# A change to a kernel

A Trainium2 kernel in raw Bass for eight cores. Each change is traced through the code before it is run; then its result is given, and at the end why.

## The inputs

From the reference program:

~~~python
D_MODEL = 1024
BATCH = 1
SEQ = 512
DEPTH = 1
N_MIXERS = 3
HEAD_DIM = 64
N_HEADS = D_MODEL // HEAD_DIM
Q_DIM = N_HEADS * HEAD_DIM
Q_BLOCK = 128
ALIBI_MAX = 8.0
NORM_EPS = 1e-6
NEG_BIG = -1e30
FORCE_SCORE = 1e4
NSA_KV_HEADS = 4
NSA_GROUP = N_HEADS // NSA_KV_HEADS
NSA_KV_DIM = NSA_KV_HEADS * HEAD_DIM
CMP_BLOCK = 32
CMP_STRIDE = 16
CMP_HIDDEN = 256
SEL_BLOCK = 64
N_SELECT = 16
NSA_WINDOW = 512
NSA_IN = Q_DIM + 6 * NSA_KV_DIM + 3 * N_HEADS
SWA_KV_HEADS = 2
SWA_GROUP = N_HEADS // SWA_KV_HEADS
SWA_KV_DIM = SWA_KV_HEADS * HEAD_DIM
SWA_WINDOW = 128
SWA_IN = Q_DIM + 2 * SWA_KV_DIM
FOX_HEADS = N_HEADS
FOX_IN = 3 * Q_DIM + FOX_HEADS
D_FF = 2816
CONV_WIDTH = 3
N_NSA_LAYERS = (DEPTH - 0 + N_MIXERS - 1) // N_MIXERS
N_SWA_LAYERS = (DEPTH - 1 + N_MIXERS - 1) // N_MIXERS
N_FOX_LAYERS = (DEPTH - 2 + N_MIXERS - 1) // N_MIXERS
kernel_name = 'hybrid_nsa_swa_fox_convglu'
_drawn_inputs = setup_inputs
def setup_inputs(seed: int = 0) -> dict:
    key = jax.random.key(seed)
    k = jax.random.split(key, 20)
    def dense(kk, shape, fan_in):
        return jax.random.normal(kk, shape, jnp.float32) * fan_in ** -0.5
    def gain(kk, shape):
        return 1.0 + 0.05 * jax.random.normal(kk, shape, jnp.float32)
    return {
        'x': jax.random.normal(k[0], (BATCH, SEQ, D_MODEL), jnp.float32),
        'attn_norm': gain(k[1], (DEPTH, D_MODEL)),
        'mlp_norm': gain(k[2], (DEPTH, D_MODEL)),
        'final_norm': gain(k[3], (D_MODEL,)),
        'nsa_w_in': dense(k[4], (N_NSA_LAYERS, D_MODEL, NSA_IN), D_MODEL),
        'nsa_cmp_pos': 0.1 * jax.random.normal(k[5], (N_NSA_LAYERS, 2, CMP_BLOCK, HEAD_DIM), jnp.float32),
        'nsa_cmp_w1': dense(k[6], (N_NSA_LAYERS, 2, CMP_BLOCK * HEAD_DIM, CMP_HIDDEN), CMP_BLOCK * HEAD_DIM),
        'nsa_cmp_w2': dense(k[7], (N_NSA_LAYERS, 2, CMP_HIDDEN, HEAD_DIM), CMP_HIDDEN),
        'nsa_w_out': dense(k[8], (N_NSA_LAYERS, Q_DIM, D_MODEL), Q_DIM),
        'swa_w_in': dense(k[9], (N_SWA_LAYERS, D_MODEL, SWA_IN), D_MODEL),
        'swa_sinks': 0.5 * jax.random.normal(k[10], (N_SWA_LAYERS, N_HEADS), jnp.float32),
        'swa_w_out': dense(k[11], (N_SWA_LAYERS, Q_DIM, D_MODEL), Q_DIM),
        'fox_w_in': dense(k[12], (N_FOX_LAYERS, D_MODEL, FOX_IN), D_MODEL),
        'fox_f_bias': jax.random.uniform(k[13], (N_FOX_LAYERS, FOX_HEADS), jnp.float32, minval=2.0, maxval=5.0),
        'fox_w_out': dense(k[14], (N_FOX_LAYERS, Q_DIM, D_MODEL), Q_DIM),
        'mlp_w_up': dense(k[15], (DEPTH, D_MODEL, 2 * D_FF), D_MODEL),
        'mlp_conv_w': dense(k[16], (DEPTH, CONV_WIDTH, 2 * D_FF), CONV_WIDTH),
        'mlp_conv_b': 0.02 * jax.random.normal(k[17], (DEPTH, 2 * D_FF), jnp.float32),
        'mlp_w_down': dense(k[18], (DEPTH, D_FF, D_MODEL), D_FF),
    }
def setup_inputs(seed=0):
    import zlib
    import numpy as np
    out = dict(_drawn_inputs(seed))
    spreads = {}
    factors = {'mlp_conv_b': 4.121}
    for name, (base, spread) in spreads.items():
        noise = np.random.default_rng([zlib.crc32(name.encode()), seed]).standard_normal(out[name].shape)
        drawn = base * np.exp(spread * noise) if base else spread * noise
        out[name] = __import__('jax').numpy.asarray(drawn.astype(out[name].dtype))
    for name, factor in factors.items():
        out[name] = (out[name] * factor).astype(out[name].dtype)
    return out
~~~

## The kernel

This version passes the check below. Parts that the changes do not touch are left out, as marked.

~~~python
from contextlib import ExitStack
import numpy as np
import concourse.bass as bass
from concourse import mybir
F32 = mybir.dt.float32
F32R = mybir.dt.float32r
ALU = mybir.AluOpType
ACT = mybir.ActivationFunctionType
AX = mybir.AxisListType.X
CORES = 8
P = 128
T = 512
D = 1024
KT = D // P
TB = T // P
HD = 64
HEADS = D // HD
GROUPS = 4
R = HEADS // GROUPS
KV = GROUPS * HD
COL_KC, COL_VC, COL_KS, COL_VS, COL_KW, COL_VW, COL_GATE = (D + n * KV for n in range(7))
GATES = 3 * HEADS
CMP, STRIDE = 32, 16
NC = T // STRIDE
TP = T + CMP // 2
CJ = CMP * HD // P
HID = 256
HH = HID // P
FF = 2816
FT = FF // P
TAPS = 3
EPS = 1e-6
SCALE = HD ** -0.5
MASKED = 1e32
GELU_C = 0.7978845608028654
OWN = T // CORES
HALO = TAPS - 1
Q = OWN + HALO
Q0 = T - Q
PAIRS = GROUPS // 2
TILES = GROUPS * R * OWN // P
UNITS = TILES + 1
HROWS = HEADS * HALO
GQ = R * Q
BRANCHES = 2
N_KCVC = 0
N_Q = N_KCVC + GROUPS
N_KS = N_Q + KT
N_KW = N_KS + PAIRS
N_V = N_KW + PAIRS
N_W1 = N_V + 4
N_OUT = N_W1 + 2 * CJ // 4
N_UP = N_OUT + KT
N_DOWN = N_UP + 2 * FT
N_END = N_DOWN + FT
SPLIT = [n for n in range(N_W1) if not N_Q <= n < N_KS]
WHOLE = [n for n in range(N_END) if n not in SPLIT]
CHUNK = 4
CHUNK_BLOCKS = [CHUNK] * (FT // CHUNK) + [FT % CHUNK]
CHUNKS = len(CHUNK_BLOCKS)
SIDES = 2
DH, DQ = D // 2, D // 4
HTOK = 32
SPAIRS = 2 * PAIRS * BRANCHES
PROBS = 2 * SPAIRS + 1
BROWS = BRANCHES * HROWS
BIASES = 4
DVE_CHUNK = 3
DVE_TILES = {0: (0, 3), 1: (3, 6), 2: (6, 8)}
WARM = 18
HALO_PLACE = SPAIRS
T_ORDER = list(range(SPAIRS)) + [PROBS - 1] + list(range(SPAIRS, PROBS - 1)) + list(range(PROBS, PROBS + 3))
COPIES_ACT, COPIES_DVE = (PROBS + 3) // 2 + 1, (PROBS + 3) // 2 + GROUPS - 1
W1_PLACES = [1, 3, 5, 8, 10, 13, 14, 15]
RING = 10
SPLIT_RING = 3
LATE_C2, LATE_PARTS, LATE_KEYS, LATE_FIRST, LATE_LAST, LATE_HALF = 4, 2 * SPLIT_RING, 4, 4, 1, 2
LATE_EARLY = LATE_C2 + LATE_PARTS + LATE_KEYS + LATE_FIRST + LATE_HALF
LATE = LATE_EARLY + LATE_LAST + LATE_HALF
def chunk_tiles(c):
    return CHUNK_BLOCKS[c] * SIDES
def up_tile(c, k):
    w = CHUNK_BLOCKS[c] * P * SIDES
    return N_UP + sum(CHUNK_BLOCKS[:c]) * SIDES + k * w // D, k * w % D
N_HALO = up_tile(DVE_CHUNK, 0)[0]
def last_up_tile(c):
    return up_tile(c, KT - 1)[0]
def convs(c):
    return SIDES * sum(CHUNK_BLOCKS[:c + 1])
V_AGAIN, V_MGAIN = 0, KT
V_POS = 2 * KT
V_TAP = V_POS + 2 * CJ
V_CB = V_TAP + TAPS * 2 * FT
V_END = V_CB + 2 * FT
C_DIST, C_DISTH = 0, T
C_BC = 2 * T
C_SLOPE = C_BC + UNITS * NC
C_VALID = C_SLOPE + UNITS
C_HALO = C_VALID + UNITS
C_HEAD = C_HALO + 1
C_END = C_HEAD + HEADS
def tile_places():
    table = [(n % RING, n - RING if n >= RING else None) for n in range(N_W1 + RING)]
    free = [(RING + s, None) for s in range(LATE_EARLY)] + [(table[n][0], n) for n in range(N_W1, N_OUT)]
    free += [(RING + s, None) for s in range(LATE_EARLY, LATE)]
    for n in range(N_END - len(table)):
        if n >= len(free):
            used = N_OUT + n - (LATE + N_OUT - N_W1)
            free.append((table[used][0], used))
        table.append(free[n])
    return table
PLACES = tile_places()
def slot_of(n):
    return PLACES[n]
def fills(n):
    s, before = slot_of(n)
    return 1 if before is None else 1 + fills(before)
def split_index(n):
    return SPLIT.index(n)
def unit_of(n):
    p, r = divmod(n, 4)
    return p // 2, p % 2, r // 2, r % 2
def build(nc):
    x_d = nc.dram_tensor("xT", [KT, P, T], F32, kind="ExternalInput").ap()
    xq_d = nc.dram_tensor("x_own", [P, DH], F32, kind="ExternalInput").ap()
    xh_d = nc.dram_tensor("x_halo", [P, DQ], F32, kind="ExternalInput").ap()
    w_d = nc.dram_tensor("weights", [N_END, P, D], F32, kind="ExternalInput").ap()
    vec_d = nc.dram_tensor("vectors", [P, V_END], F32, kind="ExternalInput").ap()
    tab_d = nc.dram_tensor("positions", [P, C_END], F32, kind="ExternalInput").ap()
    wg_d = nc.dram_tensor("w_gate", [P, KT, GATES], F32, kind="ExternalInput").ap()
    w2k_d = nc.dram_tensor("w2_k", [P, HH, P], F32, kind="ExternalInput").ap()
    w2v_d = nc.dram_tensor("w2_v", [P, HH, HD], F32, kind="ExternalInput").ap()
    fg_d = nc.dram_tensor("final_gain", [P, DH], F32, kind="ExternalInput").ap()
    out_d = nc.dram_tensor("out", [P, DH], F32, kind="ExternalOutput").ap()
    with ExitStack() as ctx:
        place = [(nc.sbuf_base + 31) // 32 * 32]
        def size(shape):
            n = 4
            for s in shape[1:]:
                n *= s
            return (n + 31) // 32 * 32
        def at(off, name, shape, dt=F32):
            assert off + size(shape) <= nc.sbuf_usable_end, (name, off)
            return nc.alloc_sbuf_tensor_at(name, shape, dt, offset=off)
        def sb(name, shape, dt=F32):
            off = place[0]
            place[0] = off + size(shape)
            return at(off, name, shape, dt)
        def sem(name):
            return ctx.enter_context(nc.semaphore(name))
# ... lines 151 to 153 left out
        x1, x1h = sb("x1", [P, DH]), sb("x1h", [P, DQ])
# ... lines 155 to 158 left out
        sumsq, meansq, rstd_tok = sb("sumsq", [P, TB + 6]), sb("meansq", [P, TB + 5]), sb("rstd_tok", [P, TB + 5])
# ... lines 160 to 176 left out
        xT = at(off, "xT_s", [P, KT, T])
# ... lines 178 to 183 left out
        result, sq1 = at(off + 3 * size([P, KT, Q]), "result", [P, DH]), at(off + 3 * size([P, KT, Q]) + DH * 4, "sq1", [P, DH])
# ... lines 185 to 191 left out
        sq = at(off, "sq", [P, KT, T])
# ... lines 193 to 200 left out
        after = [off]
        def late_sb(name, shape, dt=F32):
            after[0] += size(shape)
            assert after[0] <= off + size([P, BRANCHES, TB, GROUPS, GQ])
            return at(after[0] - size(shape), name, shape, dt)
        aT = late_sb("aT", [P, FT, OWN])
# ... lines 207 to 209 left out
        fgain = late_sb("fgain", [P, DH])
# ... lines 211 to 214 left out
        slots = [sb(f"slot{s}", [P, D]) for s in range(RING)]
# ... lines 216 to 220 left out
        bank = [ctx.enter_context(nc.psum_tensor(f"bank{n}", [P, 512], F32)) for n in range(8)]
        sc, tr = bank[4:6], bank[6:8]
# ... lines 223 to 226 left out
        own_in, fgain_in = sem("own_in"), sem("fgain_in")
        const_ready, mean_done, rstd_done = sem("const_ready"), sem("mean_done"), sem("rstd_done")
        blk_done, bias_done, p_scaled = sem("blk_done"), sem("bias_done"), sem("p_scaled")
        sq_done, sq_added = sem("sq_done"), sem("sq_added")
        conv0, u_factor_done = sem("conv0"), sem("u_factor_done")
        own_out, rows_made, rows_ready, uh_copied, uhT_done = sem("own_out"), sem("rows_made"), sem("rows_ready"), sem("uh_copied"), sem("uhT_done")
        hT_h_done, wh_done, hq_done = sem("hT_h_done"), sem("wh_done"), sem("hq_done")
        row_done, q_copied, gate_copied = sem("row_done"), sem("q_copied"), sem("gate_copied")
        q_done, gate_tanh, exp_done, gel_tanh = sem("q_done"), sem("gate_tanh"), sem("exp_done"), sem("gel_tanh")
        v_done, pt_act, g_tanh, c_exp = sem("v_done"), sem("pt_act"), sem("g_tanh"), sem("c_exp")
        c2_shifted = sem("c2_shifted")
        x1_squared, halo_mult, halo_summed = sem("x1_squared"), sem("halo_mult"), sem("halo_summed")
        uT_done, a_high, y_copied, x2_squared = sem("uT_done"), sem("a_high"), sem("y_copied"), sem("x2_squared")
        dve_low, hT_done, diag_step, diag_done = sem("dve_low"), sem("hT_done"), sem("diag_step"), sem("diag_done")
        c2_done, k_done = sem("c2_done"), sem("k_done")
        gate_step, gates_done, masked = sem("gate_step"), sem("gates_done"), sem("masked")
        gel_copied, gel_step, gel_done, cmp_done = sem("gel_copied"), sem("gel_step"), sem("gel_done"), sem("cmp_done")
        gel_turned, gelT_done = sem("gel_turned"), sem("gelT_done")
        recip_done, rs_done, pt_dve = sem("recip_done"), sem("rs_done"), sem("pt_dve")
        c_step, c_shifted, c_scaled = sem("c_step"), sem("c_shifted"), sem("c_scaled")
        oT_even, oT_odd, x1_done, hT2_done = sem("oT_even"), sem("oT_odd"), sem("x1_done"), sem("hT2_done")
        u_copied, conv1, conv_done, silu_done = sem("u_copied"), sem("conv1"), sem("conv_done"), sem("silu_done")
        act_done, aT_done, y_added, x2_done, out_done = (
            sem("act_done"), sem("aT_done"), sem("y_added"), sem("x2_done"), sem("out_done"))
        ms_ready, row_ready, v_ready = sem("ms_ready"), sem("row_ready"), sem("v_ready")
        split_used, whole = sem("split_tiles_used"), sem("whole_tiles_used")
        gate_ready, gates_ready, qT_ready = sem("gate_ready"), sem("gates_ready"), sem("qT_ready")
        scores_ready, cmp_ready, tr_ready, o_ready = sem("scores_ready"), sem("cmp_ready"), sem("tr_ready"), sem("o_ready")
        comp_ready = sem("comp_ready")
        hT2_ready, uT_ready = sem("hT2_ready"), sem("uT_ready")
        block = ctx.enter_context(nc.Block())
        def wait_tile(eng, n):
            eng.wait_ge(slot_in[slot_of(n)[0]], 16 * fills(n))
        def wait_low(eng, i):
            eng.wait_ge(dve_low, i + 1)
        def wait_used(eng, n):
            if n in SPLIT:
                eng.wait_ge(split_used, split_index(n) + 1)
            else:
                eng.wait_ge(whole, WHOLE.index(n) + 1)
        def rows(unit):
            return slice(0, HROWS) if unit == TILES else slice(0, P)
        def halo_cols(g):
            return slice(g * R * HALO, (g + 1) * R * HALO)
        def half(g):
            return slice(HD * (g % 2), HD * (g % 2) + HD)
        def channel(c, side, b):
            return side * FT + CHUNK * c + b
        def slope(unit, r):
            return tab[r, C_SLOPE + unit:C_SLOPE + unit + 1]
        def score_rows(n):
            return slice(0, BROWS) if n == PROBS - 1 else slice(0, P)
        def bank_t(n):
            return (sc[0], sc[1], tr[0], tr[1])[n % 4]
        def score_bank(n):
            return (tr[0], tr[1], sc[0], sc[1])[n % 4]
        def pt_unit(eng, copy, place_, done):
# ... lines 284 to 288 left out
            elif n == PROBS - 1:
                src = src[:, 0:TB * BROWS].rearrange("p (k b g c) -> p b k g c", k=TB, b=BRANCHES, g=GROUPS)
                for b in range(BRANCHES):
                    copy(pt[:, b, :, :, R * OWN:GQ], src[:, b]).then_inc(done, 1)
            elif n < PROBS + 2:
                i = n - PROBS
                copy(pc_T[:, i * P:i * P + P], src[:, 0:P]).then_inc(done, 1)
            else:
                for g in range(GROUPS):
                    r = slice(NC * g, NC * g + NC)
                    copy(pc_T[r, R * OWN:GQ], src[r, halo_cols(g)]).then_inc(done, 1)
        def o_copy(g, copy, done):
            js, src = slice(R * (g // 2), R * (g // 2) + R), bank[g // 2][half(g), :]
            copy(oT[half(g), js, HALO:Q], src[:, 0:R * OWN].rearrange("p (j t) -> p j t", t=OWN)).then_inc(done, 1)
            copy(oT[half(g), js, 0:HALO], src[:, R * OWN:GQ].rearrange("p (j t) -> p j t", t=HALO)).then_inc(done, 1)
        @block.sync
        def _(sp):
            def x_block(k):
                sp.dma_start(xT[:, k, :], x_d[k]).then_inc(x_in[k], 16)
            sp.dma_start(slots[0][:, 0:DH], w_d[0, :, 0:DH]).then_inc(first_in, 16)
            x_block(0)
            sp.dma_start(slots[0][:, DH:D], w_d[0, :, DH:D]).then_inc(slot_in[0], 16)
            x_block(1)
            for n in range(1, N_END):
                s, before = slot_of(n)
                if 2 <= n <= KT // 2:
                    sp.wait_ge(x_in[2 * n - 3], 16)
                if before in SPLIT:
                    wait_low(sp, split_index(before))
                elif before is not None:
                    wait_used(sp, before)
                    if N_HALO <= before < N_HALO + KT:
                        sp.wait_ge(halo_mult, HALO * (before - N_HALO + 1))
                elif s == RING:
                    sp.wait_ge(blk_done, 4 * GROUPS)
                elif s == RING + LATE_C2:
                    wait_used(sp, N_V + 3)
                elif s == RING + LATE_C2 + LATE_PARTS:
                    sp.wait_ge(masked, PROBS)
                elif s == RING + LATE_C2 + LATE_PARTS + LATE_KEYS:
                    sp.wait_ge(tr_ready, SPAIRS)
                elif s == RING + LATE_EARLY - LATE_HALF:
                    wait_used(sp, N_W1 + 3)
                elif s == RING + LATE_EARLY:
                    sp.wait_ge(tr_ready, PROBS)
                elif s == RING + LATE_EARLY + LATE_LAST:
                    wait_used(sp, N_OUT - 1)
                sp.dma_start(slots[s][:, :], w_d[n]).then_inc(slot_in[s], 16)
                if n < KT // 2:
                    x_block(2 * n)
                    x_block(2 * n + 1)
                if n == N_V:
                    sp.dma_start(x1[:, :], xq_d).then_inc(own_in, 16)
                    sp.dma_start(x1h[:, :], xh_d).then_inc(own_in, 16)
                if n == N_DOWN:
                    sp.wait_ge(o_ready, PAIRS)
                    sp.dma_start(fgain[:, :], fg_d).then_inc(fgain_in, 16)
            sp.wait_ge(out_done, 1)
            sp.dma_start(out_d, result[:, :]).then_inc(stored, 16)
            sp.wait_ge(stored, 16)
        @block.gpsimd
        def _(pool):
# ... lines 351 to 373 left out
            def root(n, cols_):
                pool.wait_ge(mean_done, n + 1)
                g_.tensor_tensor(rstd_tok[:, cols_], meansq[:, cols_], half_pow[:, cols_], ALU.pow).then_inc(rstd_done, 1)
            def bias_unit(i):
                if i >= BIASES:
                    pool.wait_ge(masked, 4 * ((i - BIASES) // 2 + 1))
                if i < TILES:
                    h, pr, e = i // 4, i // 2 % 2, i % 2
                    unit, r, c = 4 * h + 2 * e + pr, slice(0, P), C_DIST
                else:
                    unit, r, c = TILES, slice(0, BROWS), C_DISTH
                g_.tensor_scalar(bias[r, i % BIASES, :], tab[r, c:c + T], slope(unit, r), 1.0, ALU.mult, ALU.mult).then_inc(bias_done, 1)
# ... lines 386 to 398 left out
            def scale(n):
                r = score_rows(n)
                g_.tensor_scalar(prob[r, n, :], prob[r, n, :], rs[r, n:n + 1], 1.0, ALU.mult, ALU.mult).then_inc(p_scaled, 1)
            def conv_begin(c):
                pool.wait_ge(uT_done, c + 1)
                if c >= 2:
                    pool.wait_ge(act_done, c - 1)
                for side in range(SIDES):
                    for b in range(CHUNK_BLOCKS[c]):
                        m = channel(c, side, b)
                        g_.tensor_scalar(conv[:, c % 2, side, b, :], uT[:, c % 2, side, b, HALO:Q], vec[:, V_TAP + 2 * 2 * FT + m:V_TAP + 2 * 2 * FT + m + 1],
                                         vec[:, V_CB + m:V_CB + m + 1], ALU.mult, ALU.add).then_inc(conv0, 1)
            pool.wait_ge(hT_done, KT)
            pool.wait_ge(dve_low, 2)
            g_.tensor_tensor(hq[:, :, :], xT[:, :, T - P:T], vec[:, V_AGAIN:V_AGAIN + KT].unsqueeze(2).broadcast_to([P, KT, P]), ALU.mult).then_inc(hq_done, 1)
            root(0, slice(0, TB + 2))
            pool.wait_ge(tab_in, 16)
# ... lines 416 to 426 left out
            pool.wait_ge(rstd_done, 2)
            g_.tensor_copy(u_factor[:, 0:1], rstd_tok[:, TB + 2:TB + 3]).then_inc(u_factor_done, 1)
            g_.tensor_tensor(u_factor[:, 1:2], rstd_tok[:, TB + 3:TB + 4], tab[:, C_HALO:C_HALO + 1], ALU.mult).then_inc(u_factor_done, 1)
            for c in range(CHUNKS):
                conv_begin(c)
            root(2, slice(TB + 4, TB + 5))
        @block.scalar
        def _(act):
# ... lines 435 to 437 left out
            a.activation(table_first[:, :], ones[:, 0:1], ACT.Copy)
            def high(i):
                n = SPLIT[i]
                wait_tile(act, n)
                if i >= SPLIT_RING:
                    act.wait_ge(split_used, i - SPLIT_RING + 1)
                a.activation(wh[:, i % SPLIT_RING, :], slots[slot_of(n)[0]][:, :], ACT.Copy).then_inc(wh_done, 1)
            def highs(first, end):
                for i in range(first, end):
                    high(i)
            def copy(dst, src):
                return a.activation(dst, src, ACT.Copy)
            def exp(n):
                r = score_rows(n)
                act.wait_ge(masked, n + 1)
                a.activation(prob[r, n, :], prob[r, n, :], ACT.Exp, scale=-1.0, bias=mn[r, n:n + 1], accum_out=sums[r, n:n + 1]).then_inc(exp_done, 1)
            def exps(first, end):
                for n in range(first, end):
                    exp(n)
            i_ks, i_kw, i_v = (split_index(n) for n in (N_KS, N_KW, N_V))
            act.wait_ge(first_in, 16)
            a.activation(wh[:, 0, 0:DH], slots[0][:, 0:DH], ACT.Copy).then_inc(first_high, 1)
            act.wait_ge(vec_in, 16)
            for k in range(KT):
                act.wait_ge(x_in[k], 16)
                a.activation(hT_h[:, k, :], xT[:, k, :], ACT.Identity, scale=vec[:, V_AGAIN + k:V_AGAIN + k + 1]).then_inc(hT_h_done, 1)
                if k == 0:
                    wait_tile(act, 0)
                    a.activation(wh[:, 0, DH:D], slots[0][:, DH:D], ACT.Copy).then_inc(wh_done, 1)
                if k in (1, 3):
                    high(k // 2 + 1)
            high(3)
            a.dma_start(wg[:, :, :], wg_d).then_inc(wg_in, 16)
            a.dma_start(tab[:, :], tab_d).then_inc(tab_in, 16)
            a.dma_start(w2k[:, :, :], w2k_d).then_inc(w2_in, 16)
            a.dma_start(w2v[:, :, :], w2v_d).then_inc(w2_in, 16)
            for k in range(KT):
                a.activation(sq[:, k, :], xT[:, k, :], ACT.Square).then_inc(sq_done, 1)
            high(i_ks)
            act.wait_ge(row_ready, 1)
            copy(rstd[:, :], sc[1][:, :]).then_inc(row_done, 1)
            highs(i_ks + 1, i_ks + 2)
            high(i_kw)
            act.wait_ge(rstd_done, 1)
            wait_used(act, N_KS - 1)
            a.activation(q_tok[:, :], tr[0][:, :], ACT.Identity, scale=rstd_tok[:, TB:TB + 1]).then_inc(q_copied, 1)
            a.activation(qh_tok[:, :], tr[1][:, 0:DQ], ACT.Identity, scale=rstd_tok[:, TB + 1:TB + 2]).then_inc(q_copied, 1)
            act.wait_ge(gate_ready, 1)
            a.activation(gate_tok[:, :], sc[0][:, GATES:2 * GATES], ACT.Identity, scale=rstd_tok[:, TB - 1:TB]).then_inc(gate_copied, 1)
            act.wait_ge(c2_done, 2 * GROUPS)
            for c in range(2):
                copy(c2[c][HD:P, :, 0:T - 1], c2[c][0:HD, :, 1:T]).then_inc(c2_shifted, 1)
            high(i_kw + 1)
            act.wait_ge(const_ready, 17)
            act.wait_ge(qT_ready, 2)
            a.activation(qT[:, :, :].rearrange("p (e k) t -> p k e t", e=2), tr[0][:, :].rearrange("p (k e t) -> p k e t", e=2, t=OWN),
                         ACT.Copy, scale=-SCALE).then_inc(q_done, 1)
# ... lines 495 to 509 left out
            def gelu_tanh(c):
                act.wait_ge(gel_step, 3 * c + 3)
                a.activation(gel2[:, c, :], gel2[:, c, :], ACT.Tanh, scale=GELU_C).then_inc(gel_tanh, 1)
            high(i_v + 3)
            def v_tokens(t):
                if t < TB - 1:
                    act.wait_ge(v_ready, t + 1)
                else:
                    wait_used(act, N_V + 3)
                a.activation(v[:, t, :], bank[t][:, :], ACT.Identity, scale=rstd_tok[:, t:t + 1]).then_inc(v_done, 1)
            exps(0, 12)
            v_tokens(0)
# ... lines 522 to 541 left out
            act.wait_ge(x1_done, 1)
            a.activation(sq1[:, :], x1[:, :], ACT.Square, accum_out=sumsq[:, TB + 2:TB + 3]).then_inc(x1_squared, 1)
            act.wait_ge(x1_done, 2)
            a.activation(sq1h[:, :], x1h[:, :], ACT.Square, accum_out=sumsq[:, TB + 3:TB + 4]).then_inc(x1_squared, 1)
            def u_copy(c):
                w = CHUNK_BLOCKS[c] * P
                wait_used(act, last_up_tile(c))
                if c == 0:
                    act.wait_ge(u_factor_done, 2)
                if c >= 2:
                    act.wait_ge(uT_ready, c - 1)
                a.activation(u_tok[:, c % 2, 0:w], bank[c % 2][:, 0:w], ACT.Identity, scale=u_factor[:, 0:1]).then_inc(u_copied, 1)
                if c == DVE_CHUNK:
                    act.wait_ge(halo_summed, 1)
                a.activation(uh_tok[:, c % 2, 0:w // 2], bank[2 + c % 2][:, 0:w // 2], ACT.Identity, scale=u_factor[:, 1:2]).then_inc(uh_copied, 1)
            def gate_silu(c):
                act.wait_ge(conv_done, convs(c))
                n = CHUNK_BLOCKS[c]
                a.activation(th[:, c % 2, 0:n, :], conv[:, c % 2, 1, 0:n, :], ACT.Tanh, scale=0.5).then_inc(g_tanh, 1)
            def channels_first(c):
                n = CHUNK_BLOCKS[c]
                act.wait_ge(uT_ready, c + 1)
                if c >= 2:
                    act.wait_ge(conv_done, convs(c - 2))
                copy(uT[:, c % 2, :, 0:n, HALO:Q], tr[0][:, 0:n * P].rearrange("p (b s t) -> p s b t", b=n, s=SIDES)).then_inc(uT_done, 1)
# ... lines 567 to 578 left out
        def _(dve):
            v_ = nc.vector
            def gain(col):
                return vec[:, col:col + 1]
            def lows(*which):
                for i in which:
                    r = i % SPLIT_RING
                    dve.wait_ge(wh_done, i + 1)
                    v_.tensor_tensor(wl[:, r, :], slots[slot_of(SPLIT[i])[0]][:, :], wh[:, r, :].bitcast(F32), ALU.subtract).then_inc(dve_low, 1)
# ... lines 588 to 628 left out
            def keys(b, h):
                wait_used(dve, (N_KS, N_KW)[b] + h)
                v_.tensor_tensor(kT[b][:, h, :], bank[2 * b + h][:, :], rstd[:, :], ALU.mult).then_inc(k_done, 1)
# ... lines 632 to 650 left out
            def masks(first, end):
                for n in range(first, end):
                    r, i = score_rows(n), 2 * (n // 4) + n % 2
                    dve.wait_ge(scores_ready, n // 2 + 1)
                    dve.wait_ge(bias_done, i + 1)
                    v_.tensor_tensor_reduce(prob[r, n, :], score_bank(n)[r, :], bias[r, i % BIASES, :], 1.0, 10 * MASKED, ALU.add, ALU.min,
                                            mn[r, n:n + 1]).then_inc(masked, 1)
# ... lines 658 to 671 left out
            def gelu_begin(c):
                x_, y_ = gel_tok[:, c, :], gel2[:, c, :]
                wait_used(dve, N_W1 + 4 * c + 3)
                v_.tensor_copy(x_, bank[2 * c][:, 0:HID]).then_inc(gel_copied, 1)
                dve.wait_ge(gel_copied, c + 1)
                v_.tensor_tensor(y_, x_, x_, ALU.mult).then_inc(gel_step, 1)
                dve.wait_ge(gel_step, 3 * c + 1)
                v_.tensor_scalar(y_, y_, 0.044715, 1.0, ALU.mult, ALU.add).then_inc(gel_step, 1)
                dve.wait_ge(gel_step, 3 * c + 2)
                v_.tensor_tensor(y_, y_, x_, ALU.mult).then_inc(gel_step, 1)
            def gelu_end(c):
                x_, y_ = gel_tok[:, c, :], gel2[:, c, :]
                dve.wait_ge(gel_tanh, c + 1)
                v_.tensor_scalar(y_, y_, 0.5, 0.5, ALU.mult, ALU.add).then_inc(gel_done, 1)
                dve.wait_ge(gel_done, 2 * c + 1)
                v_.tensor_tensor(x_, y_, x_, ALU.mult).then_inc(gel_done, 1)
            def gel_channels(c):
                dve.wait_ge(gel_turned, c + 1)
                v_.tensor_copy(gel[:, c, :, :], bank[2 * c + 1][:, 0:HID].rearrange("p (h n) -> p h n", h=HH)).then_inc(gelT_done, 1)
# ... lines 691 to 707 left out
            def c_wait(n):
                dve.wait_ge(c_step, n)
            def by_group(z):
                return z.rearrange("p (h e r) n -> p h e r n", h=PAIRS, e=2)
            def by_heads(z):
                return z.rearrange("p (r h e) n -> p h e r n", h=PAIRS, e=2)
            dve.wait_ge(comp_ready, 1)
            bc = tab[:, C_BC:C_BC + TILES * NC].rearrange("p (u n) -> p u n", n=NC)
            for e in range(2):
                v_.tensor_tensor(by_heads(pc[:, 0:TILES, :])[:, :, e], bank[e][:, 0:TILES * NC // 2].rearrange("p (h r n) -> p h r n", h=PAIRS, n=NC),
                                 by_group(bc)[:, :, e], ALU.add).then_inc(c_step, 1)
            v_.tensor_tensor(pc[0:HROWS, TILES, :], bank[0][0:HROWS, TILES * NC:UNITS * NC], tab[0:HROWS, C_BC + TILES * NC:C_BC + UNITS * NC],
                             ALU.add).then_inc(c_step, 1)
            c_wait(3)
            v_.tensor_reduce(mn_c[:, :], pc[:, :, :], AX, ALU.min).then_inc(c_step, 1)
# ... lines 723 to 725 left out
            dve.wait_ge(c_exp, 1)
            v_.tensor_reduce(sums_c[:, :], pc[:, :, :], AX, ALU.add).then_inc(c_step, 1)
            c_wait(5)
            v_.reciprocal(rs_c[:, :], sums_c[:, :]).then_inc(c_step, 1)
# ... lines 730 to 750 left out
            dve.wait_ge(own_out, 1)
            v_.tensor_tensor(x1[:, :], sc[0][:, :], x1[:, :], ALU.add).then_inc(x1_done, 1)
            dve.wait_ge(hT2_ready, 1)
            mgain = vec[:, V_MGAIN:V_MGAIN + KT]
            v_.tensor_tensor(hT2[:, :, :].rearrange("p (h k) t -> p h k t", h=2), tr[0][:, :].rearrange("p (k h t) -> p h k t", h=2, t=OWN),
                             mgain.rearrange("p (h k) -> p h k", h=2).unsqueeze(3).broadcast_to([P, 2, KT // 2, OWN]), ALU.mult).then_inc(hT2_done, 1)
            wait_used(dve, N_UP - 1)
            v_.tensor_tensor(x1h[:, :], sc[1][:, 0:DQ], x1h[:, :], ALU.add).then_inc(x1_done, 1)
            dve.wait_ge(hT2_ready, 2)
            v_.tensor_tensor(hT2h[:, :, :].rearrange("p (q k) t -> p q k t", q=4), tr[1][:, 0:DQ].rearrange("p (k q t) -> p q k t", q=4, t=HTOK),
                             mgain.rearrange("p (q k) -> p q k", q=4).unsqueeze(3).broadcast_to([P, 4, KT // 4, HTOK]), ALU.mult).then_inc(hT2_done, 1)
            dve.wait_ge(rows_ready, 1)
            v_.tensor_scalar(meansq[:, TB + 2:TB + 4], sc[1][:, DQ:DQ + 2], 1.0 / D, EPS, ALU.mult, ALU.add).then_inc(mean_done, 1)
            def conv_halo(c):
                n = CHUNK_BLOCKS[c]
                dve.wait_ge(uT_ready, c + 1)
                src = tr[1][:, 0:n // 2 * P].rearrange("p (b s h t) -> p s h b t", b=n // 2, s=SIDES, h=2)
                if c:
                    dve.wait_ge(conv_done, convs(c - 1))
                for side in range(SIDES):
                    v_.tensor_copy(uT[:, c % 2, side, 0:n, 0:HALO].rearrange("p (h b) t -> p h b t", h=2), src[:, side, :, :, 0:HALO]).then_inc(uhT_done, 1)
            def conv_end(c):
                for tap, done in ((1, conv1), (0, conv_done)):
                    for side in range(SIDES):
                        for b in range(CHUNK_BLOCKS[c]):
                            m = channel(c, side, b)
                            dve.wait_ge(conv0 if tap else conv1, convs(c - 1) + side * CHUNK_BLOCKS[c] + b + 1)
                            if tap == 1 and side == 0 and b == 0:
                                dve.wait_ge(uhT_done, 2 * c + 2)
                            v_.scalar_tensor_tensor(conv[:, c % 2, side, b, :], uT[:, c % 2, side, b, tap:tap + OWN], gain(V_TAP + tap * 2 * FT + m),
                                                    conv[:, c % 2, side, b, :], ALU.mult, ALU.add).then_inc(done, 1)
            def silu(c):
                s, n = c % 2, CHUNK_BLOCKS[c]
                dve.wait_ge(g_tanh, c + 1)
                v_.scalar_tensor_tensor(th[:, s, 0:n, :], th[:, s, 0:n, :], 1.0, conv[:, s, 1, 0:n, :], ALU.add, ALU.mult).then_inc(silu_done, 1)
                dve.wait_ge(silu_done, c + 1)
                v_.scalar_tensor_tensor(aT[:, CHUNK * c:CHUNK * c + n, :], th[:, s, 0:n, :], 0.5, conv[:, s, 0, 0:n, :], ALU.mult, ALU.mult).then_inc(act_done, 1)
            def halo_tiles(first, end):
                for k in range(first, end):
                    tile = slots[slot_of(N_HALO + k)[0]]
                    wait_tile(dve, N_HALO + k)
                    for t in range(HALO):
                        if k == 0:
                            v_.tensor_scalar(acc[:, t, :], tile[:, :], hT2h[:, k, t:t + 1], 1.0, ALU.mult, ALU.mult).then_inc(halo_mult, 1)
                        else:
                            dve.wait_ge(halo_mult, HALO * (k - 1) + t + 1)
                            v_.scalar_tensor_tensor(acc[:, t, :], tile[:, :], hT2h[:, k, t:t + 1], acc[:, t, :], ALU.mult, ALU.add).then_inc(halo_mult, 1)
            dve.wait_ge(hT2_done, 2)
            for c in range(CHUNKS + 1):
                if c:
                    silu(c - 1)
                if c in DVE_TILES:
                    halo_tiles(*DVE_TILES[c])
                if c < CHUNKS:
                    conv_halo(c)
                    conv_end(c)
            wait_used(dve, N_END - 1)
            for z in range(2):
                v_.tensor_tensor(x1[:, DQ * z:DQ * z + DQ], sc[0][:, DQ * z:DQ * z + DQ], x1[:, DQ * z:DQ * z + DQ], ALU.add).then_inc(x2_done, 1)
            dve.wait_ge(rows_ready, 2)
            v_.tensor_scalar(meansq[:, TB + 4:TB + 5], sc[1][:, DQ + 2:DQ + 3], 1.0 / D, EPS, ALU.mult, ALU.add).then_inc(mean_done, 1)
            dve.wait_ge(x2_done, 2)
            dve.wait_ge(fgain_in, 16)
            dve.wait_ge(rstd_done, 3)
            v_.scalar_tensor_tensor(result[:, :], x1[:, :], rstd_tok[:, TB + 4:TB + 5], fgain[:, :], ALU.mult, ALU.mult).then_inc(out_done, 1)
        @block.tensor
        def _(pe):
            t_ = nc.tensor
            def parts(n):
                wait_low(pe, split_index(n))
                return split_index(n) % SPLIT_RING
            def project(n, dst):
                s = parts(n)
                for k in range(KT):
                    c = slice(k * P, (k + 1) * P)
                    t_.matmul(dst[:, :], wh[:, s, c], hT_h[:, k, :], start=(k == 0), stop=False)
                    t_.matmul(dst[:, :], wl[:, s, c], hT_h[:, k, :], start=False, stop=False)
                    m = t_.matmul(dst[:, :], wh[:, s, c], hT_l[:, k, :], start=False, stop=(k == KT - 1))
                m.then_inc(split_used, 1)
            def project_blocks(i):
                s = N_KCVC + i
                for kk in range(2):
                    k = 2 * i + kk
# ... lines 834 to 844 left out
            def own_tokens(n, dst, h, first, last):
                wait_tile(pe, n)
                for z in range(2):
                    m = t_.matmul(dst[OWN * z:OWN * z + OWN, :], h[:, HALO:Q], slots[slot_of(n)[0]][:, DH * z:DH * z + DH], start=first, stop=last)
                return m
            def halo_tokens(n, dst, h, first, last):
                for q in range(4):
                    m = t_.matmul(dst[HTOK * q:HTOK * q + HTOK, 0:DQ], h[:, 0:HTOK], slots[slot_of(n)[0]][:, DQ * q:DQ * q + DQ], start=first, stop=last)
                m.then_inc(whole, 1)
            pe.wait_ge(const_ready, 1)
            for _ in range(WARM):
# ... lines 856 to 872 left out
            pe.wait_ge(diag_done, 1)
            t_.matmul(sc[1][:, :], ones[:, :], diag, start=True, stop=True).then_inc(row_ready, 1)
            pe.wait_ge(wg_in, 16)
            for k in range(KT):
# ... lines 877 to 887 left out
            pe.wait_ge(gate_copied, 1)
            t_.matmul(sc[1][:, 64:64 + GATES], to_rows[:, :, :].rearrange("p e t -> p (e t)"), gate_tok[:, :], start=True, stop=True).then_inc(gates_ready, 1)
            t_.matmul(sc[1][0:BROWS, P:P + GATES], to_halo[:, :, :].rearrange("p h t -> p (h t)"), gate_tok[:, :], start=True, stop=True)\
                .then_inc(gates_ready, 1)
# ... lines 892 to 910 left out
            def halo_scores():
                pe.wait_ge(masked, PROBS - 4)
                for h in range(PAIRS):
                    for b in range(BRANCHES):
                        m = t_.matmul(tr[0][HROWS * b:HROWS * b + HROWS, :], q_halo[:, h, :], kT[b][:, h, :], start=(h == 0), stop=(h == PAIRS - 1))
                m.then_inc(scores_ready, 1)
# ... lines 917 to 936 left out
            def turn_gel(c):
                pe.wait_ge(gel_done, 2 * c + 2)
                for h in range(HH):
                    m = t_.transpose(bank[2 * c + 1][:, h * P:(h + 1) * P], gel_tok[:, c, h * P:(h + 1) * P], ident[:, :])
                m.then_inc(gel_turned, 1)
            def compressed_keys():
                pe.wait_ge(w2_in, 32)
                pe.wait_ge(gelT_done, 1)
                for h in range(HH):
                    m = t_.matmul(bank[1][:, 0:P], w2k[:, h, :], gel[:, 0, h, :], start=(h == 0), stop=(h == HH - 1))
                m.then_inc(cmp_ready, 1)
            def compressed_values():
                pe.wait_ge(gelT_done, 2)
                for h in range(HH):
                    for g in range(GROUPS):
                        m = t_.matmul(bank[2][g * NC:(g + 1) * NC, 0:HD], gel[:, 1, h, g * NC:(g + 1) * NC], w2v[:, h, :], start=(h == 0), stop=(h == HH - 1))
                m.then_inc(cmp_ready, 1)
            def compressed_scores():
                pe.wait_ge(cmp_done, 2)
                pe.wait_ge(gate_tanh, 3)
                for u in range(TILES):
                    g, pr = divmod(u, 2)
                    j = R * (g // 2) + 2 * pr
                    c = (u // 4 * 2 + pr) * NC
                    t_.matmul(bank[g % 2][:, c:c + NC], qT[half(g), j:j + 2, :].rearrange("p j t -> p (j t)"), kc_g[half(g), g // 2, :], start=True, stop=True)
                for h in range(PAIRS):
                    m = t_.matmul(bank[0][0:HROWS, TILES * NC:UNITS * NC], q_halo[:, h, :], kc_g[:, h, :], start=(h == 0), stop=(h == PAIRS - 1))
                m.then_inc(comp_ready, 1)
            def with_w1(c, m_):
                if c == 0 and m_ % 2:
                    transposes(m_ // 2)
                elif c == 1 and m_ in W1_PLACES:
                    transposes(SPAIRS + W1_PLACES.index(m_))
                elif c == 1 and m_ == 6:
                    turn_gel(0)
                elif c == 1 and m_ == 9:
                    compressed_keys()
                elif c == 1 and m_ == 11:
                    compressed_scores()
# ... lines 976 to 1008 left out
            def weighted(h, b):
                for k in range(TB):
                    for g in (2 * h, 2 * h + 1):
                        t_.matmul(bank[h][half(g), 0:GQ], v[:, k, b * KV + g * HD:b * KV + g * HD + HD], pt[:, b, k, g, :],
                                  start=(b == 0 and k == 0), stop=False)
            def weighted_compressed(h):
                for g in (2 * h, 2 * h + 1):
                    r = slice(NC * g, NC * g + NC)
                    m = t_.matmul(bank[h][half(g), 0:GQ], vc[r, :], pc_T[r, :], start=False, stop=True)
                m.then_inc(o_ready, 1)
# ... lines 1019 to 1043 left out
            for j in range(KT):
                halo_tokens(N_OUT + j, sc[1], oT[:, j, :], j == 0, j == KT - 1)
                if j == R - 1:
                    pe.wait_ge(x1_done, 1)
                    for k in range(4):
                        m = t_.transpose(tr[0][:, k * P:(k + 1) * P], x1[:, k * P:(k + 1) * P], ident[:, :])
                    m.then_inc(hT2_ready, 1)
            def halo_channels():
                pe.wait_ge(x1_done, 2)
                for k in range(2):
                    m = t_.transpose(tr[1][:, k * P:(k + 1) * P], x1h[:, k * P:(k + 1) * P], ident[:, :])
                m.then_inc(hT2_ready, 1)
            def channels(c):
                pe.wait_ge(u_copied, c + 1)
# ... lines 1058 to 1065 left out
                for b in range(CHUNK_BLOCKS[c] // 2):
                    m = t_.transpose(tr[1][:, b * P:(b + 1) * P], uh_tok[:, c % 2, b * P:(b + 1) * P], ident[:, :])
                m.then_inc(uT_ready, 1)
            def sum_halo():
                pe.wait_ge(halo_mult, HALO * KT)
                for t in range(HALO):
                    for q in range(4):
                        m = t_.matmul(bank[2 + DVE_CHUNK % 2][HTOK * q:HTOK * q + HTOK, 0:DQ], pick[:, t, :], acc[:, t, DQ * q:DQ * q + DQ],
                                      start=(t == 0), stop=(t == HALO - 1))
                m.then_inc(halo_summed, 1)
            for c in range(CHUNKS):
# ... lines 1077 to 1082 left out
                def side(k, z):
                    n, col = up_tile(c, k)
                    return slots[slot_of(n)[0]][:, col + w * z:col + w * z + w]
                for k in range(KT):
# ... lines 1087 to 1089 left out
                    if c == DVE_CHUNK:
                        m.then_inc(whole, 1)
                    if k == 3 and c == 0:
                        halo_channels()
# ... lines 1094 to 1097 left out
                    if k == 5 and c == 0:
                        pe.wait_ge(rows_made, 6)
                        pe.wait_ge(x1_squared, 2)
                        t_.matmul(sc[1][:, DQ:DQ + 1], halves[:, :], sumsq[:, TB + 2:TB + 3], start=True, stop=True)
                        t_.matmul(sc[1][:, DQ + 1:DQ + 2], quarters[:, :], sumsq[:, TB + 3:TB + 4], start=True, stop=True).then_inc(rows_ready, 1)
                if c == 0:
                    pe.wait_ge(hT2_done, 2)
                for k in range(KT if c != DVE_CHUNK else 0):
                    for q in range(4):
                        n, col = up_tile(c, k)
                        m = t_.matmul(bank[2 + c % 2][HTOK * q:HTOK * q + HTOK, 0:w // 2], hT2h[:, k, :],
                                      slots[slot_of(n)[0]][:, col + w // 2 * q:col + w // 2 * (q + 1)], start=(k == 0), stop=(k == KT - 1))
                    if k == KT - 1 or up_tile(c, k)[0] != up_tile(c, k + 1)[0]:
                        m.then_inc(whole, 1)
            for f in range(FT):
                if f == 2:
                    channels(CHUNKS - 1)
                wait_tile(pe, N_DOWN + f)
                if f % CHUNK == 0:
                    pe.wait_ge(act_done, f // CHUNK + 1)
                for h in range(2):
                    m = t_.matmul(sc[0][OWN * h:OWN * h + OWN, :], aT[:, f, :], slots[slot_of(N_DOWN + f)[0]][:, 512 * h:512 * h + 512],
                                  start=(f == 0), stop=(f == FT - 1))
                m.then_inc(whole, 1)
            for z in range(2):
                pe.wait_ge(x2_squared, z + 1)
                m = t_.matmul(sc[1][:, DQ + 2:DQ + 3], halves[:, :], sumsq[:, TB + 4 + z:TB + 5 + z], start=(z == 0), stop=(z == 1))
            m.then_inc(rows_ready, 1)
def head_order():
    return [2 * R * (j // R) + j % R + R * e for j in range(KT) for e in range(2)]
def positions(core):
    first = T - OWN * (core + 1)
    w = np.arange(T)
    start = STRIDE * np.arange(NC)
    tab = np.zeros((P, C_END), np.float32)
    slopes = 2.0 ** (-8.0 * np.arange(1, HEADS + 1) / HEADS)
    row = np.arange(P)
    units = [(row, T - OWN + row % OWN, lambda u: 2 * u + row // OWN)] * TILES
    hrow = np.arange(HROWS)
    units.append((hrow, Q0 + hrow % HALO, lambda u: hrow // HALO))
    for u, (r, tok, head) in enumerate(units):
        dist = tok[:, None] - w[None, :]
# ... lines 1140 to 1157 left out
    def cols(w, *starts):
        return np.concatenate([w[:, :, c:c + HD] for c in starts], axis=2).transpose(1, 0, 2)
    def pair(w, c):
        return cols(w, c, c + HD)
# ... lines 1162 to 1181 left out
    def by_partition(a):
        a = np.asarray(a)
        return a.reshape(-1, P).T
# ... lines 1185 to 1208 left out
~~~

## The check

Each version is built for the chip and then run in the instruction-level simulator with its race detector on. The run must end, and the outputs must be finite and agree with the reference within bounds. A version can fail by a data race, a semaphore race, a deadlock, NaN or inf, wrong values, a read of memory that it has not written, or a refusal by the build. The simulator fills memory that was never written with NaN and refuses most reads of bytes that still belong to an earlier tile.

## Change 1, to the kernel above

~~~diff
--- before.py
+++ after.py
@@ -74,6 +74,7 @@
 W1_PLACES = [1, 3, 5, 8, 10, 13, 14, 15]
 RING = 10
 SPLIT_RING = 3
+LAST_DOWN = 3
 LATE_C2, LATE_PARTS, LATE_KEYS, LATE_FIRST, LATE_LAST, LATE_HALF = 4, 2 * SPLIT_RING, 4, 4, 1, 2
 LATE_EARLY = LATE_C2 + LATE_PARTS + LATE_KEYS + LATE_FIRST + LATE_HALF
 LATE = LATE_EARLY + LATE_LAST + LATE_HALF
@@ -248,12 +249,13 @@
         u_copied, conv1, conv_done, silu_done = sem("u_copied"), sem("conv1"), sem("conv_done"), sem("silu_done")
         act_done, aT_done, y_added, x2_done, out_done = (
             sem("act_done"), sem("aT_done"), sem("y_added"), sem("x2_done"), sem("out_done"))
+        gained = sem("gained")
         ms_ready, row_ready, v_ready = sem("ms_ready"), sem("row_ready"), sem("v_ready")
         split_used, whole = sem("split_tiles_used"), sem("whole_tiles_used")
         gate_ready, gates_ready, qT_ready = sem("gate_ready"), sem("gates_ready"), sem("qT_ready")
         scores_ready, cmp_ready, tr_ready, o_ready = sem("scores_ready"), sem("cmp_ready"), sem("tr_ready"), sem("o_ready")
         comp_ready = sem("comp_ready")
-        hT2_ready, uT_ready = sem("hT2_ready"), sem("uT_ready")
+        hT2_ready, uT_ready, down_done = sem("hT2_ready"), sem("uT_ready"), sem("down_done")
         block = ctx.enter_context(nc.Block())
         def wait_tile(eng, n):
             eng.wait_ge(slot_in[slot_of(n)[0]], 16 * fills(n))
@@ -468,12 +470,12 @@
                     high(k // 2 + 1)
             high(3)
             a.dma_start(wg[:, :, :], wg_d).then_inc(wg_in, 16)
+            for k in range(KT):
+                a.activation(sq[:, k, :], xT[:, k, :], ACT.Square).then_inc(sq_done, 1)
+            high(i_ks)
             a.dma_start(tab[:, :], tab_d).then_inc(tab_in, 16)
             a.dma_start(w2k[:, :, :], w2k_d).then_inc(w2_in, 16)
             a.dma_start(w2v[:, :, :], w2v_d).then_inc(w2_in, 16)
-            for k in range(KT):
-                a.activation(sq[:, k, :], xT[:, k, :], ACT.Square).then_inc(sq_done, 1)
-            high(i_ks)
             act.wait_ge(row_ready, 1)
             copy(rstd[:, :], sc[1][:, :]).then_inc(row_done, 1)
             highs(i_ks + 1, i_ks + 2)
@@ -804,15 +806,18 @@
                 if c < CHUNKS:
                     conv_halo(c)
                     conv_end(c)
-            wait_used(dve, N_END - 1)
             for z in range(2):
+                dve.wait_ge(down_done, z + 1)
                 v_.tensor_tensor(x1[:, DQ * z:DQ * z + DQ], sc[0][:, DQ * z:DQ * z + DQ], x1[:, DQ * z:DQ * z + DQ], ALU.add).then_inc(x2_done, 1)
+            dve.wait_ge(fgain_in, 16)
+            for z in range(2):
+                dve.wait_ge(x2_done, z + 1)
+                v_.tensor_tensor(result[:, DQ * z:DQ * z + DQ], x1[:, DQ * z:DQ * z + DQ], fgain[:, DQ * z:DQ * z + DQ], ALU.mult).then_inc(gained, 1)
             dve.wait_ge(rows_ready, 2)
             v_.tensor_scalar(meansq[:, TB + 4:TB + 5], sc[1][:, DQ + 2:DQ + 3], 1.0 / D, EPS, ALU.mult, ALU.add).then_inc(mean_done, 1)
-            dve.wait_ge(x2_done, 2)
-            dve.wait_ge(fgain_in, 16)
+            dve.wait_ge(gained, 2)
             dve.wait_ge(rstd_done, 3)
-            v_.scalar_tensor_tensor(result[:, :], x1[:, :], rstd_tok[:, TB + 4:TB + 5], fgain[:, :], ALU.mult, ALU.mult).then_inc(out_done, 1)
+            v_.tensor_scalar(result[:, :], result[:, :], rstd_tok[:, TB + 4:TB + 5], 1.0, ALU.mult, ALU.mult).then_inc(out_done, 1)
         @block.tensor
         def _(pe):
             t_ = nc.tensor
@@ -1115,10 +1120,17 @@
                 wait_tile(pe, N_DOWN + f)
                 if f % CHUNK == 0:
                     pe.wait_ge(act_done, f // CHUNK + 1)
-                for h in range(2):
-                    m = t_.matmul(sc[0][OWN * h:OWN * h + OWN, :], aT[:, f, :], slots[slot_of(N_DOWN + f)[0]][:, 512 * h:512 * h + 512],
-                                  start=(f == 0), stop=(f == FT - 1))
-                m.then_inc(whole, 1)
+                if f < FT - LAST_DOWN:
+                    for h in range(2):
+                        m = t_.matmul(sc[0][OWN * h:OWN * h + OWN, :], aT[:, f, :], slots[slot_of(N_DOWN + f)[0]][:, DH * h:DH * h + DH],
+                                      start=(f == 0), stop=False)
+                    m.then_inc(whole, 1)
+            for z in range(2):
+                for f in range(FT - LAST_DOWN, FT):
+                    for h in range(2):
+                        m = t_.matmul(sc[0][OWN * h:OWN * h + OWN, DQ * z:DQ * z + DQ], aT[:, f, :],
+                                      slots[slot_of(N_DOWN + f)[0]][:, DH * h + DQ * z:DH * h + DQ * z + DQ], start=False, stop=(f == FT - 1 and z == 1))
+                m.then_inc(down_done, 1)
             for z in range(2):
                 pe.wait_ge(x2_squared, z + 1)
                 m = t_.matmul(sc[1][:, DQ + 2:DQ + 3], halves[:, :], sumsq[:, TB + 4 + z:TB + 5 + z], start=(z == 0), stop=(z == 1))
~~~

### Trace

1. Hunks in order.
 - `LAST_DOWN = 3`: a new constant.
 - New semaphores `gained` and `down_done`.
 - ACT queue: the DMAs for `tab`, `w2k` and `w2v` move behind eight Square activations and `high(i_ks)`. This touches `tab_in`, `w2_in` and `sq_done`.
 - DVE tail: `wait_used(dve, N_END - 1)` is removed and each half of the `x1` add waits `down_done`. Two products into `result` increment `gained`, and the final op becomes a `tensor_scalar` on `result`.
 - PE down projection: the last three tiles run in two column halves of `sc[0]`. They increment `down_done` and no longer `whole`.

2. Moved DMAs: can `high(i_ks)` now wait on something that needs `tab`, `w2k` or `w2v`?
 - N_Q=4, N_KS=12, N_KW=14, N_V=16, N_W1=20, so SPLIT is 0..3, 12, 13, 14, and so on, and `i_ks`=4.
 - `high(4)` waits for tile 12 and for `split_used` >= 2.
 - Tile 12 sits in slot 2 behind tile 2, so SP waits `dve_low` >= 3. That needs `wh_done` 3, which `high(2)` gave earlier.
 - `split_used` 2 comes from the first block projections, whose printed inputs are weights and `hT`. `project_blocks` is partly left out.
 - The printed pool waits on `tab_in` only after `hq` and `root(0, ...)`. The PE waits on `w2_in` only in `compressed_keys`.
 - No printed line feeds a table back into `high(4)`, and the readers still wait on `tab_in` and `w2_in`. The move costs time only.

3. Removed increments on `whole`: who waits for the counts of down tiles 99, 100 and 101?
 - N_OUT=28, N_UP=36, N_DOWN=80, N_END=102. LATE_EARLY=20 and LATE=23.
 - The table starts with 30 entries and `free` has 20+8+3=31. The last tile, 101, has free index 71, so `used` = 28+71-31 = 68.
 - The largest `before` is therefore 68, below 80, and no load waits on a down tile.
 - The one printed wait on `N_END - 1` was removed in the same change, so `whole` starves nobody in the printed lines.

4. PE loop by hand.
 - f=0: wait for tile 80 and `act_done` 1, then two matmuls of 512 columns with `start=True`, one for partitions 0..63 and one for 64..127.
 - f=2: `channels(5)` runs. f=18: the last full-width pair, `stop=False`.
 - f=19, 20, 21: only waits. f=20 waits `act_done` 6, and CHUNKS=6, so it is satisfiable.
 - z=0: tiles 99, 100 and 101 go into `sc[0]` columns 0..255. The weight slices are 0..255 for h=0 and 512..767 for h=1. The last matmul increments `down_done` to 1.
 - z=1: the same tiles go into columns 256..511, with weight slices 256..511 and 768..1023. Then `down_done` becomes 2.
 - Every output column receives each of the 22 tiles once, and `start` is set only at f=0, so no later matmul clears the bits. The sums are right.
 - Matmuls complete in program order, so an increment on the last of each group covers the earlier ones.

5. What does `stop` do for z=0? It is False on all of its matmuls. The Trainium skill's PSUM page says `last_mm` has no observable effect and that a synchronised partial-sum read is allowed. Whether a check objects is not shown, so this stays an uncertainty.

6. The new DVE reader of `sc[0]`: what orders it against the PE?
 - Reader z=0: `dve.wait_ge(down_done, z + 1)`, so `down_done` >= 1, then `v_.tensor_tensor(x1[:, 0:256], sc[0][:, 0:256], ...)` over all 128 partitions.
 - Writer: right after that increment the PE issues six matmuls into `sc[0][OWN * h:..., 256:512]`. No wait stands between the z=0 and z=1 groups.
 - Addresses are disjoint (bytes 0..1023 against 1024..2047 per partition). But `sc = bank[4:6]`, and each bank tensor is `[P, 512]` F32, exactly 2 KiB, so both halves lie in PSUM bank 4.
 - Quadrants: h=0 writes partitions 0..63 and h=1 writes 64..127, while the DVE reads 0..127. Every quadrant is shared.
 - The Trainium skill's page "PSUM — Partial Sum Buffer" says a TensorE write and a VectorE read in one bank and quadrant at once raise `PSUM_COLLISION`, disjoint columns included, and that the hardware does not arbitrate.

7. Could another edge order the two?
 - The PE's next wait is `x2_squared`, after both groups, so nothing holds the z=1 matmuls back for the DVE.
 - The DVE read waits only for count 1 and not for 2. The old `wait_used(dve, N_END - 1)` kept the read behind every write into the bank, and that wait is gone.
 - In time, six 256-column matmuls last several hundred nanoseconds, while the DVE is released at their start. Overlap is the likely schedule.
 - The second DVE read waits `down_done` 2, after which the PE writes only `sc[1]`, so that read is safe. The conflict belongs to z=0.

8. Remaining DVE tail.
 - `result` z reads `x1` after `x2_done` z+1 and `fgain` after `fgain_in` 16. The final op waits `gained` 2 and `rstd_done` 3, and works elementwise in place from SBUF.
 - `result` takes 2048 bytes and `sq1` starts at `+ DH * 4`, so the squares do not overlap it. x·gain·rstd matches the old product up to rounding.
 - The ACT squares of `x1` halves are left out. They only read `x1` alongside the gain product, and two readers of `x1` in SBUF do not race.
 - `out_done` still follows the last write before the store.

9. Weighing. Semaphore counts, tile reuse, slices and final values hold. One unclosed place is the PE writing columns 256..511 of bank 4 while the DVE reads columns 0..255 of that bank, with no semaphore between them. No earlier failure appears in the printed code. The forecast is a PSUM bank conflict, found in the down projection's last two groups. The doubt is whether the detector judges by bank or by bytes.

Verdict before the run: it fails with a data race (chance of passing: 20 in 100).

### Result

The version failed with a data race.

~~~text
PsumBankConflict: PSUM bank conflict (core 0): DVE READ(bank4) and the earlier PE WRITE(bank4) both use PSUM bank 4, partitions 0-31, and nothing orders them: the earlier instruction is PE instruction #962 and engine DVE is only synchronized with PE instructions through #961.
Prior Instruction I-2486 :  PE Matmult out=[dt.float32@bank4_set+256:[[512, 64], [1, 256]]] in=[dt.float32@slot13_134_set+256:[[1024, 128], [1, 256]], dt.float32@aT_111_set+1216:[[1408, 128], [1, 64]]] start_tensor_calc=False stop_tensor_calc=False tile_size=(128, 64) tile_position=(0, 0) 
Current Instruction I-1261 : DVE TensorTensor wait:S[down_done]>=1 out=[dt.float32@x1_56_set:[[512, 128], [1, 256]]] in=[dt.float32@bank4_set:[[512, 128], [1, 256]], dt.float32@x1_56_set:[[512, 128], [1, 256]]] op=AluOpType.add  update:S[x2_done]++1
~~~

## Trying a fix

Steps 6 and 7 of the trace hold. PE #962 is the first z=1 matmul: `bank4_set+256` is column 256, weights start at `slot13_134_set+256`, and `aT_111_set+1216` is f = 19. DVE waits only for `down_done` >= 1, hence #961. A repair must separate the halves by bank.

~~~diff
--- before.py
+++ after.py
@@ -809,5 +809,5 @@
             for z in range(2):
                 dve.wait_ge(down_done, z + 1)
-                v_.tensor_tensor(x1[:, DQ * z:DQ * z + DQ], sc[0][:, DQ * z:DQ * z + DQ], x1[:, DQ * z:DQ * z + DQ], ALU.add).then_inc(x2_done, 1)
+                v_.tensor_tensor(x1[:, DQ * z:DQ * z + DQ], (sc[0], bank[0])[z][:, 0:DQ], x1[:, DQ * z:DQ * z + DQ], ALU.add).then_inc(x2_done, 1)
             dve.wait_ge(fgain_in, 16)
             for z in range(2):
@@ -1122,13 +1122,14 @@
                     pe.wait_ge(act_done, f // CHUNK + 1)
                 if f < FT - LAST_DOWN:
-                    for h in range(2):
-                        m = t_.matmul(sc[0][OWN * h:OWN * h + OWN, :], aT[:, f, :], slots[slot_of(N_DOWN + f)[0]][:, DH * h:DH * h + DH],
-                                      start=(f == 0), stop=False)
+                    for z in range(2):
+                        for h in range(2):
+                            m = t_.matmul((sc[0], bank[0])[z][OWN * h:OWN * h + OWN, 0:DQ], aT[:, f, :],
+                                          slots[slot_of(N_DOWN + f)[0]][:, DH * h + DQ * z:DH * h + DQ * z + DQ], start=(f == 0), stop=False)
                     m.then_inc(whole, 1)
             for z in range(2):
                 for f in range(FT - LAST_DOWN, FT):
                     for h in range(2):
-                        m = t_.matmul(sc[0][OWN * h:OWN * h + OWN, DQ * z:DQ * z + DQ], aT[:, f, :],
-                                      slots[slot_of(N_DOWN + f)[0]][:, DH * h + DQ * z:DH * h + DQ * z + DQ], start=False, stop=(f == FT - 1 and z == 1))
+                        m = t_.matmul((sc[0], bank[0])[z][OWN * h:OWN * h + OWN, 0:DQ], aT[:, f, :],
+                                      slots[slot_of(N_DOWN + f)[0]][:, DH * h + DQ * z:DH * h + DQ * z + DQ], start=False, stop=(f == FT - 1))
                 m.then_inc(down_done, 1)
             for z in range(2):
~~~

The z=1 matmuls now write bank 0 while DVE reads bank 4, so that pair no longer meets. Each bank starts at f = 0 and sums 22 tiles. The new risk is the last reader of bank 0, `u_copy(4)`. `channels(4)` waits for `u_copied` 5 and must lie in the chunk loop, since the down loop calls only chunk 5. Its call is not printed, which leaves a small doubt. Both products into `result` still follow `down_done` 2. Chance of passing: 88 in 100.

The patched version passed the check.

The pass confirms that reads of bank 4 under `down_done` >= 1 are now clear of the z=1 writes, and that bank 0 was free; the patched version was not run on a chip. It cures the fault and keeps the overlap. It gives up full-width matmuls: 38 of 512 columns become 76 of 256. "A repair must separate the halves by bank" is false: both reads waiting for `down_done` >= 2 would also order them. The place of the `channels(4)` call was inferred around left-out lines.

## Why change 1 failed

The rule comes from the Trainium skill's "PSUM — Partial Sum Buffer": a TensorE write and a VectorE read need an order between them when they share a bank and quadrant, even at disjoint columns. Before the change, `wait_used(dve, N_END - 1)` put both reads behind the last write.

On a chip, accesses that overlap raise `PSUM_COLLISION`, status 1004, and the reader mostly gets wrong data. The failing version on a chip: not run.

The trace in hindsight. Steps 6 and 7 decided it, and both hold.

The result settles the doubt of step 9: the detector judges by bank, since the columns were disjoint. It does not settle step 5, because the patched version closes each bank's group with `stop=(f == FT - 1)` before its read. Step 2 leaned on the left-out `project_blocks`, and step 8 on the left-out squares of `x1`; the pass showed no fault in either. The duration in step 7 is an estimate; the message needs only the missing order. The trace named no second fault, and the pass showed none.

To carry over. When a PSUM result is split so that another engine reads one part while TensorE fills the rest, compare bank and quadrant, not columns, and check that the reader's count covers every TensorE write into that bank and quadrant up to the writer's next wait on the reader.
